# A change to a kernel

A Trainium2 kernel in raw Bass. Each change is traced through the code before it is run; then its result is given, and at the end why.

## The inputs

From the reference program:

~~~python
D_MODEL = 1024
BATCH = 1
SEQ = 512
DEPTH = 2
N_MIXERS = 2
MIX_WIDTH = D_MODEL
X_WIDTH = D_MODEL // 4
N_X_HEADS = 4
X_HEAD_DIM = X_WIDTH // N_X_HEADS
SEQ_MIX_WIDTH = MIX_WIDTH - X_WIDTH
LIN_HEAD_DIM = 128
N_LIN_HEADS = SEQ_MIX_WIDTH // LIN_HEAD_DIM
CONV_WIDTH = 4
CHUNK = 64
SB_HEAD_DIM = 64
N_SB_HEADS = SEQ_MIX_WIDTH // SB_HEAD_DIM
SB_BLOCK = 128
N_MEM = 256
D_FF = 4 * D_MODEL
EPS = 1e-6
N_A_LAYERS = (DEPTH + 1) // 2
N_B_LAYERS = DEPTH // 2
IN_A = 4 * SEQ_MIX_WIDTH + 2 * N_LIN_HEADS + X_WIDTH
IN_B = 3 * SEQ_MIX_WIDTH + X_WIDTH
DEPTH_2 = 1
MEM_LEN = 256
POOL_WIDTH = D_MODEL // 2
POOL_WINDOWS = (2, 4, 8, 16)
POOL_GROUPS = len(POOL_WINDOWS)
POOL_GROUP_WIDTH = POOL_WIDTH // POOL_GROUPS
DIFF_HEADS = 4
DIFF_HEAD_DIM = 64
DIFF_V_DIM = 2 * DIFF_HEAD_DIM
Q_WIDTH = DIFF_HEADS * 2 * DIFF_HEAD_DIM
ATTN_WIDTH = DIFF_HEADS * DIFF_V_DIM
MIX_WIDTH_2 = POOL_WIDTH + ATTN_WIDTH
Q_BLOCK = 128
ROPE_THETA = 10000.0
CROSS_HEADS = 4
NORM_EPS = 1e-6
def setup_inputs(seed=0):
    out = dict(first_inputs(seed))
    for name, value in second_inputs(seed + 1).items():
        if name != "x":
            out[name + "_2"] = value
    return out
def setup_inputs(seed=0):
    import zlib
    import numpy as np
    out = dict(_drawn_inputs(seed))
    spreads = {}
    factors = {'mem_norm': 3.485,
     'dt_bias_a': 8.0,
     'g_mix_2': 8.0,
     'pool_scale_2': 8.0,
     'lambda_q1_2': 8.0,
     'lambda_k1_2': 8.0,
     'lambda_q2_2': 4.113,
     'lambda_k2_2': 8.0,
     'g_subln_2': 34.511,
     'g_cross_2': 8.0,
     'g_mem_2': 8.0,
     'g_mlp_2': 16.411,
     'g_final_2': 8.03}
    for name, (base, spread) in spreads.items():
        noise = np.random.default_rng([zlib.crc32(name.encode()), seed]).standard_normal(out[name].shape)
        drawn = base * np.exp(spread * noise) if base else spread * noise
        out[name] = jnp.asarray(drawn.astype(out[name].dtype))
    for name, factor in factors.items():
        out[name] = (out[name] * factor).astype(out[name].dtype)
    return out
~~~

## The kernel

This version passes the check below. Parts that the changes do not touch are left out, as marked.

~~~python
import numpy as np
import concourse.bass as bass
from concourse import mybir
from contextlib import ExitStack
F32 = mybir.dt.float32
F32R = mybir.dt.float32r
ALU = mybir.AluOpType
ACT = mybir.ActivationFunctionType
AX = mybir.AxisListType
P = 128
S = 512
D = 1024
KD = D // P
# ... lines 14 to 19 left out
UC = 256
# ... lines 21 to 31 left out
U0, NU, KIND = {}, {}, []
for _name, _n, _kind in PHASES:
    U0[_name], NU[_name] = len(KIND), _n
# ... lines 35 to 37 left out
R0 = {name: u - KEY_UNITS * (u > KEYS) for name, u in U0.items()}
del KIND[KEYS:KEYS + KEY_UNITS]
RING = len(KIND)
EMPTIED = {k: [2 * KIND[:u].count(k) for u in range(RING + 1)] for k in ("act", "dve")}
SPLITS = ["mem", "A.in", "A.mix", "A.mlp", "B.in", "B.mix", "B.mlp", "C.in", "mem2", "C.mix", "C.cross", "C.att", "C.mlp"]
# ... lines 43 to 63 left out
SB_ALL = 1280
# ... lines 65 to 70 left out
emptied_act emptied_dve eps first0 first1 first2 first3 gate_silu gated gc_mm hh hi hi0 hl kb kq_mm kr_mm kv_t kv_tr l2sq
l2ss lam lam_act lo load0 load1 lo0 lt lv_p lv_x lv_y lv_yc ma_exp ma_max ma_nm ma_o ma_out ma_p
ma_pt ma_ri ma_s ma_tr mem2_in mem_in0 mem_in1 mem_in2 mem_in3 mixed o_mm ob_mm late_in ors ort osq oss out_dma
out_ready ow par_in gains_in pool_mm pool_s pool_z qd rcnt_in rk rope_cos rope_done rope_in
df_b rows_in rows_tr rq rs rsc rv sb_z sb_half sb_keep sb_beta sb_first sb_scan sb_w sb_t sb_at sb_o
# ... lines 76 to 80 left out
def program(nc, ws, xt_in, memt_in, memt2_in, par_in, con_in, rope_in, rcnt_in, out):
    ctx = ExitStack()
    with ctx:
        def sb(name, shape, dt=F32, scope=ctx, align=32):
            return scope.enter_context(nc.sbuf_tensor(name, shape, dt, align_bytes=align))
        sems = {}
        for name in SEMAPHORES.split():
# ... lines 88 to 113 left out
        HL = sb("HL", [P, KD, S], F32R, align=2048)
        HH = sb("HH", [P, KD, S], F32R)
        XT = sb("XT", [P, KD, S])
        STG = [sb(f"STG{i}", [P, KD, UC]) for i in range(2)]
        WH = [sb(f"WH{i}", [P, KD, UC], F32R) for i in range(2)]
        WL = [sb(f"WL{i}", [P, KD, UC], F32R) for i in range(2)]
# ... lines 120 to 133 left out
        PS = ctx.enter_context(nc.psum_tensor("PS", [P, 8, 512], F32))
# ... lines 135 to 148 left out
        with ExitStack() as sc:
# ... lines 150 to 162 left out
            TMP = [[sb(f"TMP{i}_{j}", [P, S], scope=sc) for j in range(3)] for i in range(2)]
# ... lines 164 to 177 left out
        with ExitStack() as sc:
# ... lines 179 to 183 left out
            KEEP0 = sb("KEEP0", [P, SB_ALL + 4], scope=sc)
            ABUF = sb("ABUF", [P, SB_ALL], scope=sc)
# ... lines 186 to 201 left out
        YF = Y[:, :, :].rearrange("p k n -> p (k n)")
# ... lines 203 to 209 left out
        KEEP = [KEEP0[:, 0:SB_ALL + 1], YF[:, SB_ALL:2 * SB_ALL + 1]]
        BETA = [YF[:, 0:SB_ALL], YF[:, 2 * SB_ALL + 4:3 * SB_ALL + 4]]
        AWT = ABUF
        FIRST = SQ[:, :, :].rearrange("p k n -> p (k n)")[:, 0:513]
        DP0 = [YF[:, 0:SB_ALL], HIGH_END[:, 0:SB_ALL]]
        DP1 = LOW_END[:, 0:SB_ALL]
        HEAD_SQ = [t[:, SB_ALL:SB_ALL + S] for t in (YF, HIGH_END, LOW_END)] + [SQ[:, 3, :]]
# ... lines 217 to 222 left out
        KEY_WL = [KEY_WL0, HL[:, 4:8, :].rearrange("p a (c n) -> p (a c) n", c=2)]
# ... lines 224 to 242 left out
        ROWS_HI = YF[0:64, 0:384]
# ... lines 244 to 263 left out
        def segments(name):
            u, n = R0[name], NU[name]
# ... lines 266 to 287 left out
            return DF_OFF[b] + (0 if c == 0 else 256 if b == 1 else 1536)
        def sums_done(n):
            return SUMS.index(n) + 1
        def bcast_done(n):
            return NORMS.index(n) + 1
        def copies_done(n):
            return sum(1 for x in NORMS[:bcast_done(n)] if x not in POSTS)
        def split_done(q, k):
            return 8 * SPLITS.index(q) + k + 1
        def added(m):
# ... lines 298 to 303 stand in the diff
        KEY_FIRST, KEY_EARLY = 2, 3
        PAIRED = ("A.mlp", "B.qk", "B.mlp", "C.u")
        VIDX = {"C.v": 0}
# ... lines 307 to 313 stand in the diff
        SB_SCORES, SB_TURNED = 2048, 0
        SB_PARTS = ((0, 512), (512, SB_ALL))
        SB_OUT = (7, 3)
        SB_ROWS = (((3, 512), (0, 128)), ((2, 384), (1, 256)))
        def row_at(c, h, x):
            wide, narrow = SB_ROWS[c][0][1], SB_ROWS[c][1][1]
            return (0, wide)[x] if h == 0 else (wide + 2 * narrow, wide + narrow)[x]
        def sb_at(c, h, t, j):
            return row_at(c, h, 0 if t == SB_ROWS[c][0][0] else 1) + j * P
        block = ctx.enter_context(nc.Block())
        @block.sync
        def _(sp):
# ... lines 326 to 330 left out
            sp.wait_ge(sems["lo"], 1)
            sp.dma_start(STG[0][:, :, :].rearrange("p k n -> p (k n)"), ws[2]).then_inc(sems["load0"], 16)
            sp.dma_start(CON[:, :], con_in).then_inc(sems["const_in"], 16)
            sp.wait_ge(sems["lo"], 2)
# ... lines 335 to 337 left out
            for first, end, skip in ((2, KEYS // 2, 0), (KEYS // 2, RING // 2, KEY_UNITS)):
                with sp.Fori(first, end) as i:
                    for j in range(2):
                        sp.wait_ge(sems["lo"], lin(j - 1, 2, i))
# ... lines 342 to 349 left out
        def _(pool):
# ... lines 351 to 368 left out
            def split_lo(u):
                place = PAIRED.index([name for name in PAIRED if R0[name] + 1 == u][0])
                pool.wait_ge(sems["hi0"], KD // 2 + 1 + place)
                pool.wait_ge(sems["lo"], u)
                pool.tensor_tensor(WL[u % 2][:, 0:4, :], STG[u % 2][:, 0:4, :], WH[u % 2][:, 0:4, :].bitcast(F32), ALU.subtract)
                pool.wait_ge(sems["hi"], u + 1)
                pool.tensor_tensor(WL[u % 2][:, 4:8, :], STG[u % 2][:, 4:8, :], WH[u % 2][:, 4:8, :].bitcast(F32), ALU.subtract)\
                    .then_inc(sems["lo"], 1)
# ... lines 377 to 379 left out
            def load_keys(r):
# ... lines 381 to 383 left out
                if r % 2 == 0:
                    mix = "AB"[r // 2] + ".mix"
                    pool.wait_ge(sems["hh"], split_done(mix, KD - 1))
                    pool.wait_ge(sems["hl"], split_done(mix, KD - 1))
# ... lines 388 to 400 left out
            def level_masks(g):
                for lv in range(6):
                    for e in range(3):
                        if lv == 0:
                            pool.wait_ge(sems["lt"], 3 * g + e + 1)
                        elif lv == 2:
                            pool.wait_ge(sems["lv_x"], 18 * g + e + 1)
                        elif lv > 2:
# ... lines 409 to 467 left out
        def _(pe):
            I_ = con("ident")
            def mm(o, l, r, start, stop, **kw):
                return pe.matmul(o, l, r, start=start, stop=stop, **kw)
            def sum_tokens(name, nt=NB, between=None):
# ... lines 473 to 484 left out
                if between:
                    between()
# ... lines 487 to 501 left out
            def product(u, i, step, xh, xl, split=None, between=None, tiles=2, ready="hl", halfway=None, beside=None,
                        order=range(KD), behind=None):
                s = u % 2
                pe.wait_ge(sems["lo"], lin(u + 1, step, i))
                def step_k(j, k, n):
                    bank = PS[:, 2 * s + j, :]
                    wh, wl = WH[s][:, k, j * P:(j + 1) * P], WL[s][:, k, j * P:(j + 1) * P]
                    mm(bank, wh, xh[:, k, :], n == 0, False)
                    mm(bank, wh, xl[:, k, :], False, False)
                    return mm(bank, wl, xh[:, k, :], False, n == KD - 1)
                if split is not None:
                    wait_bank(u, 0, i, step)
                    wait_bank(u, 1, i, step)
                    for n, k in enumerate(order):
                        if halfway and n == KD // 2:
                            halfway()
                        pe.wait_ge(sems[ready], split(n))
                        for j in range(2):
                            last = step_k(j, k, n)
                            if n == KD - 1:
                                last.then_inc(sems["tile"], 1)
                        if behind:
                            behind(n)
                    return
                for j in range(tiles):
                    wait_bank(u, j, i, step)
                    for k in range(KD):
                        last = step_k(j, k, k)
                        if beside and k < KD - 1:
                            beside(8 * j + k)
                    last.then_inc(sems["tile"], 3 - tiles)
                    if between and j == 0:
                        between()
                    if beside:
                        beside(8 * j + KD - 1)
            def projection(name, split=None, norm=None, after=None, halfway=None, order=range(KD), behind=None, x=(HH, HL)):
                def fn(u, i, step):
                    r = u - R0[name]
                    first = r == 0 and i is None
                    if first and name in PAIRED:
                        return product_pair(u, split)
                    if first and name == "C.out":
                        return out_between_heads(u, last_apply)
                    if r == 1 and name in PAIRED:
                        return
                    product(u, i, step, x[0], x[1],
                            split=(lambda k: split_done(split, k)) if first and split else None,
                            between=(lambda: spread_tokens(norm)) if norm and r == 1 and i is None else None,
                            tiles=1 if name == "A.bg" else 2, halfway=halfway if first else None, order=order,
                            behind=behind if first else None)
                    if norm and first:
                        sum_tokens(norm)
                    if after and r:
                        after(r - 1)
                run_phase(pe, name, fn)
                if after:
                    after(NU[name] - 1)
            def product_pair(u, q):
                pe.wait_ge(sems["lo"], u + 1)
# ... lines 561 to 563 left out
                def of_hi(v, j, k):
                    bank = PS[:, 2 * (v % 2) + j, :]
                    wh, wl = WH[v % 2][:, k, j * P:(j + 1) * P], WL[v % 2][:, k, j * P:(j + 1) * P]
                    mm(bank, wh, HH[:, k, :], k == 0, False)
                    mm(bank, wl, HH[:, k, :], False, False)
                def of_lo(v, j, k):
                    bank = PS[:, 2 * (v % 2) + j, :]
                    last = mm(bank, WH[v % 2][:, k, j * P:(j + 1) * P], HL[:, k, :], False, k == KD - 1)
                    if k == KD - 1:
                        last.then_inc(sems["tile"], 1)
                for k in range(KD):
                    pe.wait_ge(sems["hh"], split_done(q, k))
                    of_hi(u, 0, k)
                    of_hi(u, 1, k)
                    if k == 0:
                        pe.wait_ge(sems["lo"], u + 2)
                    of_hi(u + 1, k % 2, k // 2)
                    pe.wait_ge(sems["hl"], split_done(q, k))
# ... lines 582 to 591 left out
            def memory_rows(u, xh, xl, split=None):
                s = u % 2
                if u == 0:
                    for k in range(KD):
                        if k < KD - 2:
                            pe.wait_ge(sems["lo0"], k // 2 + 1)
                        else:
                            pe.wait_ge(sems["lo"], 1)
                        pe.wait_ge(sems["hl"], split_done(split, k))
                        for t in range(MB):
                            bank = early_bank(0, t)
                            xs = slice(t * P, (t + 1) * P)
                            mm(bank, xh[:, k, xs], WH[0][:, k, :], k == 0, False)
                            mm(bank, xl[:, k, xs], WH[0][:, k, :], False, False)
                            last = mm(bank, xh[:, k, xs], WL[0][:, k, :], False, k == KD - 1)
# ... lines 607 to 612 left out
                else:
                    pe.wait_ge(sems["lo"], u + 1)
                for t in range(MB):
# ... lines 616 to 619 left out
                    for k in range(KD):
                        if split is not None and t == 0:
                            pe.wait_ge(sems["hl"], split_done(split, k))
                        if u == 1 and (t, k) == (0, 4):
                            pe.wait_ge(sems["lo"], 2)
                        mm(bank, xh[:, k, xs], WH[s][:, k, :], k == 0, False)
                        mm(bank, xl[:, k, xs], WH[s][:, k, :], False, False)
                        last = mm(bank, xh[:, k, xs], WL[s][:, k, :], False, k == KD - 1)
                    last.then_inc(sems["tile"], 1)
            def value_rows(u, beside):
                s, r = u % 2, u - R0["B.v"]
                pe.wait_ge(sems["lo"], u + 1)
                for t in range(NB):
# ... lines 633 to 635 left out
                    elif t % 2 == 0 and p < 3:
                        pe.wait_ge(sems["emptied_dve"], emptied("dve", R0["B.memq"], p - 1))
                    elif t % 2 == 0 and p < 5:
                        pe.wait_ge(sems["emptied_act"], emptied("act", R0["B.v"] + (p - 3) // 2, (p - 3) % 2))
                    elif t % 2 == 0:
# ... lines 641 to 643 left out
                    for k in range(KD):
                        mm(bank, HH[:, k, xs], WH[s][:, k, :], k == 0, False)
                        mm(bank, HL[:, k, xs], WH[s][:, k, :], False, False)
                        last = mm(bank, HH[:, k, xs], WL[s][:, k, :], False, k == KD - 1)
# ... lines 648 to 650 left out
            def memory_beside(a, q, k, v, places, ready):
# ... lines 652 to 661 left out
                def turn(i):
                    pe.wait_ge(sems["ma_p"], 8 * a + i + 1)
                    if i % 2:
                        pe.wait_ge(sems["ma_pt"], 8 * a + i)
                    elif i:
                        pe.wait_ge(sems["ma_out"], 4 * a + i // 2)
                    for b in range(2):
                        for m in range(MB):
                            last = pe.transpose(PS[:, tbank, m * MEM + b * P:m * MEM + (b + 1) * P],
                                                HALF[i % 2][:, b * MEM + m * P:b * MEM + (m + 1) * P], I_)
                    last.then_inc(sems["ma_tr"], 1)
# ... lines 673 to 681 left out
                def step(n):
                    for i in range(8):
                        if n == places["every"] * i + places["scores"]:
                            scores(i)
                        if n == places["every"] * i + places["turn"]:
                            turn(i)
# ... lines 688 to 690 left out
            def cross_attention(q, k, v):
# ... lines 692 to 703 left out
                def turn(h):
                    e = h % 2
                    pe.wait_ge(sems["ma_p"], 16 + h + 1)
                    for b in range(NB):
                        for m in range(MB):
                            last = pe.transpose(PS[:, head_bank(h) + m, b * P:(b + 1) * P],
                                                PROB[e][:, b * MEM + m * P:b * MEM + (m + 1) * P], I_)
                    last.then_inc(sems["ma_tr"], 1)
# ... lines 712 to 720 left out
                for h in range(4):
                    if h + 2 < 4:
                        scores(h + 2)
                    turn(h)
# ... lines 725 to 739 left out
            def mlp(L):
# ... lines 741 to 746 left out
                for r in range(2 if name in PAIRED else 0, n4):
                    product(ub + r, None, 0, xh, xl, split=(lambda k: split_done(name, k)) if r == 0 else None,
                            between=(lambda: spread_tokens(name)) if r == 1 else None)
                    if r == 0:
                        sum_tokens(name)
                with pe.Fori(0, QUARTERS - 1) as q:
                    for r in range(n4):
                        product(ub + 4 + r, q, 8, uh, ul, ready="ul",
                                split=(lambda k: lin(32 * L + k + 1, 8, q)) if r == 0 else None)
                    for r in range(n4):
                        product(ub + 8 + r, q, 8, xh, xl)
                for r in range(n4):
                    product(ub + 28 + r, None, 0, uh, ul, ready="ul",
                            split=(lambda k: 32 * L + 24 + k + 1) if r == 0 else None)
            def memory_keys(r, n0, n1):
                wl, last = KEY_WL[r % 2], None
                for n in range(n0, n1):
# ... lines 764 to 767 left out
                    last = mm(out, wl[:, k, c], KXH[:, k, :], False, k == KD - 1)
                return last
            def finish_post(name):
# ... lines 771 to 777 left out
                sum_tokens(name, between=first_keys)
# ... lines 779 to 787 left out
            def delta_net():
# ... lines 789 to 838 left out
                def invert(g, between, behind):
                    for lv in range(1, 6):
# ... lines 841 to 844 left out
                        between(lv)
# ... lines 846 to 983 left out
                    last = pe.transpose(PS[:, bank, b * P:(b + 1) * P], NRM[:, 1, c:c + 1].to_broadcast([P, P]), I_)
                last.then_inc(sems["ob_mm"], 1)
            def norms_beside(n):
                if n == 0:
                    pe.wait_ge(sems["t1"], 3)
                    norm_sums(1, 4)
                if n == 1:
                    norm_rows(3, 3)
                    norm_rows(4, 4)
# ... lines 993 to 998 stand in the diff
                    wh, wl = WH[v % 2][:, k, j * P:(j + 1) * P], WL[v % 2][:, k, j * P:(j + 1) * P]
                    mm(bank, wh, HH[:, k, :], n == 0, False)
                    mm(bank, wh, HL[:, k, :], False, False)
                    last = mm(bank, wl, HH[:, k, :], False, n == KD - 1)
                    if n == KD - 1:
                        last.then_inc(sems["tile"], 1)
                pe.wait_ge(sems["lo"], u + 2)
                for n in range(KD):
                    pe.wait_ge(sems["hl"], split_done("A.mix", n))
# ... lines 1008 to 1013 left out
                for v in range(u + 2, u + NU["A.out"]):
                    product(v, None, 0, HH, HL)
            def stick_scores(n):
                g, c = n // 2, n % 2
                if n:
                    pe.wait_ge(sems["sb_beta"], n)
                for h, bank in ((0, 1), (1, 2), (0, 0), (1, 1)):
                    if (h, bank) == (1, 1):
                        pe.wait_ge(sems["sb_half"], n + 1)
                    hs = slice(64 * h, 64 * h + 64)
                    for x, (t, w) in enumerate(SB_ROWS[c]):
                        o = row_at(c, h, x)
                        a, b = max(o, 512 * bank), min(o + w, 512 * bank + 512)
                        if a < b:
                            last = mm(PSF[:, SB_SCORES + a:SB_SCORES + b], QB[hs, g, t * P:(t + 1) * P], KB[hs, g, a - o:b - o],
                                      True, True, skip_group_check=True)
# ... lines 1030 to 1038 stand in the diff
                        else:
                            pe.wait_ge(sems["emptied_act"], emptied("act", R0["B.v"] + 2, 0))
                        for o in range(*SB_PARTS[h], P):
                            last = pe.transpose(PSF[:, SB_TURNED + o:SB_TURNED + o + P], BETA[n % 2][:, o:o + P], I_)
                        last.then_inc(sems["sb_t"], 1)
                def apply(n):
                    g, c = n // 2, n % 2
                    pe.wait_ge(sems["sb_at"], 2 * n + 2)
                    if n == 2:
                        pe.wait_ge(sems["emptied_act"], emptied("act", R0["B.v"] + 2, 1))
                    if c == 0 and g >= 2:
                        pe.wait_ge(sems["hl"], split_done("B.mix", g))
                    for i, (t, j) in enumerate(SB_BLOCKS[c]):
                        for h in range(2):
                            o = sb_at(c, h, t, j)
                            last = mm(PS[64 * h:64 * h + 64, SB_OUT[g % 2], t * P:(t + 1) * P], VB[:, g, j, 64 * h:64 * h + 64],
# ... lines 1055 to 1066 stand in the diff
                        pe.wait_ge(sems["df_exp"], 8 * h)
                    for c, b in ((0, 1), (1, 3), (0, 3), (1, 2), (0, 2), (1, 0), (0, 0), (1, 1)):
                        if b == 1 and c:
                            pe.wait_ge(sems["df_b"], h + 1)
                        last = mm(PSF[:, score_at(c, b):score_at(c, b) + DF_WID[b]], QC[64 * c:64 * c + 64, h, b * P:(b + 1) * P],
                                  KC[64 * c:64 * c + 64, h, 0:DF_WID[b]], True, True)
                        if b == 1:
                            last.then_inc(sems["df_s" if c else "df_b"], 1)
                def pooled(g):
                    pe.wait_ge(sems["pool_z"], g + 1)
# ... lines 1077 to 1079 left out
                def memory_part(r, t):
# ... lines 1081 to 1083 left out
                    if t == 0:
                        pe.wait_ge(sems["lo"], u + 1)
                        if r:
                            pe.wait_ge(sems["emptied_act"], emptied("act", u - 1, 1))
                    for k in range(KD):
                        if r == t == 0:
                            pe.wait_ge(sems["hl"], split_done("mem2", k))
                        mm(out, MH2[:, k, c], WH[s][:, k, :], k == 0, False)
                        mm(out, ML2[:, k, c], WH[s][:, k, :], False, False)
                        last = mm(out, MH2[:, k, c], WL[s][:, k, :], False, k == KD - 1)
                    last.then_inc(sems["tile"], 1)
                def turn(h, r):
                    n = 3 * h + r
                    if n:
                        pe.wait_ge(sems["df_at"], n)
                    for j in ((0,), (1, 3), (2,))[r]:
                        for b in range(j, NB):
                            o = SB_OFF[j] + (b - j) * P - 512 * r
                            last = pe.transpose(PS[:, 7, o:o + P], DP0[h % 2][:, DF_OFF[b] + j * P:DF_OFF[b] + (j + 1) * P], I_)
                    last.then_inc(sems["df_tr"], 1)
# ... lines 1104 to 1112 left out
                def last_gates(u):
                    pe.wait_ge(sems["lo"], u + 1)
                    for j in range(2):
                        pe.wait_ge(sems["mixed"], 3 + j)
                        for k in range(KD):
                            wh, wl = WH[u % 2][:, k, j * P:(j + 1) * P], WL[u % 2][:, k, j * P:(j + 1) * P]
                            mm(PS[:, 6 + j, :], wh, HH[:, k, :], k == 0, False)
                            mm(PS[:, 6 + j, :], wh, HL[:, k, :], False, False)
                            last = mm(PS[:, 6 + j, :], wl, HH[:, k, :], False, k == KD - 1)
# ... lines 1122 to 1132 left out
                product(ug, None, 0, HH, HL)
                product(ug + 1, None, 0, HH, HL, between=lambda: pooled_pair(0))
                sum_tokens("mem2", MB)
                product(ug + 2, None, 0, HH, HL, between=lambda: pooled_pair(2))
# ... lines 1137 to 1141 left out
                for h in range(3):
# ... lines 1143 to 1145 left out
                    turn(h, 0)
                    memory_part(h + 1, 0)
                    turn(h, 1)
                    apply(h, 0)
                    memory_part(h + 1, 1)
                    turn(h, 2)
# ... lines 1152 to 1156 left out
            def out_between_heads(u, apply):
# ... lines 1158 to 1164 left out
                def tile_k(k):
                    pe.wait_ge(sems["hl"], split_done("C.mix", k))
                    for j in range(2):
                        bank = PS[:, 2 * (u % 2) + j, :]
                        wh, wl = WH[u % 2][:, k, j * P:(j + 1) * P], WL[u % 2][:, k, j * P:(j + 1) * P]
                        mm(bank, wh, HH[:, k, :], k == 0, False)
                        mm(bank, wh, HL[:, k, :], False, False)
                        last = mm(bank, wl, HH[:, k, :], False, k == KD - 1)
# ... lines 1173 to 1187 left out
                pe.wait_ge(sems["lo"], u + 1)
# ... lines 1189 to 1227 left out
            projection("A.qkv", split="A.in", norm="A.in", halfway=lambda: turn_keys(1))
            projection("A.memq")
            projection("A.bg")
# ... lines 1231 to 1259 left out
            for r in range(NU["A.gate"]):
                product(R0["A.gate"] + r, None, 0, HH, HL, between=lambda: beside_gate(2 * r),
# ... lines 1262 to 1268 left out
            projection("B.qk", split="B.in", norm="B.in")
            projection("B.memq")
            memory_b = memory_beside(1, lambda h: MQB[(h % 2) * 64:(h % 2) * 64 + 64, h // 2, :],
                                     lambda h: KT_MEM[1][(h % 2) * 64:(h % 2) * 64 + 64, h // 2, :],
                                     lambda h, m: V_MEM[1][:, m, h * 64:h * 64 + 64], VALUE_PLACES,
                                     lambda: pe.wait_ge(sems["emptied_dve"], emptied("dve", R0["B.memq"], 1)))
            def beside_values(n):
                memory_b(n)
                if n in STICK_PLACES:
# ... lines 1278 to 1285 stand in the diff
            projection("C.u", split="C.in", norm="C.in")
            projection("C.qk")
            projection("C.v", after=turn_values("C.v"))
            last_apply = layer_c_mixer()
            projection("C.out")
            projection("C.cq", split="C.cross", norm="C.cross", x=(UPH, UPL))
            pe.wait_ge(sems["ck"], 2 * KEY_UNITS)
            cross_attention(lambda h, c: CQ[:, 2 * h + c, :], lambda h, c: CK[:, KEY_AT[h] + c, :],
                            lambda h, c, m: CV[:, m, h * 256 + c * P:h * 256 + (c + 1) * P])
            pe.wait_ge(sems["hl"], split_done("C.att", 5))
            projection("C.co", split="C.att")
# ... lines 1297 to 1300 left out
        def _(act):
            def A(o, i, f, **kw):
                return act.activation(o, i, f, **kw)
            def split_hi(u, i=None, step=0):
# ... lines 1305 to 1308 left out
                A(WH[s][:, :, :], STG[s][:, :, :], ACT.Copy).then_inc(sems["hi"], 1)
            def split_hi_half(u, half):
# ... lines 1311 to 1316 left out
                A(WH[s][:, ks, :], STG[s][:, ks, :], ACT.Copy).then_inc(sems["hi" if half else "hi0"], 1)
            def square(name, k, src, n=S):
# ... lines 1319 to 1321 left out
                elif m >= 4:
                    act.wait_ge(sems["sqa"], added(m - 4))
                A(SQ[:, m % 4, 0:n], src, ACT.Square).then_inc(sems["sq"], 1)
            def operand(q, sums, src, gain, ready, used=None, hh=HH, n=S, k0=0, k1=KD):
# ... lines 1326 to 1329 left out
                    A(hh[:, k, 0:n], src[:, k, 0:n], ACT.Copy, scale=par(gain, k)).then_inc(sems["hh"], 1)
# ... lines 1331 to 1337 left out
            def units(name, norm=None, evac=None, behind=None, post=None):
                def fn(u, i, step):
                    first = u == R0[name] and i is None
                    if post and u == R0[name] + NU[name] - 1:
# ... lines 1342 to 1424 left out
                        act.wait_ge(sems["keys_x"], 16 * (L + 1))
                        for k in range(KD):
                            A(KXH[:, k, :], KEY_X[:, k, :], ACT.Copy, scale=par("g_mem", k)).then_inc(sems["key_hi"], 1)
                        key_weights(2 * L)
                return fn
            def key_tiles(r):
                act.wait_ge(sems["key_mm"], r + 1)
                A(CK[:, KEY_AT[r]:KEY_AT[r] + 2, :].rearrange("p f n -> p (f n)"), PS[:, 7, :], ACT.Copy).then_inc(sems["ck"], 1)
            def out_tile(name, sums):
# ... lines 1434 to 1440 stand in the diff
            def x_new(name, k):
                act.wait_ge(sems["x_new"], 8 * POSTS.index(name) + k + 1)
            def half_soft(a, i):
                sbank, e = MEM_BANKS[a][0], i % 2
                act.wait_ge(sems["ma_nm"], 8 * a + i + 1)
                if i >= 2:
                    act.wait_ge(sems["ma_tr"], 8 * a + i - 1)
                for b in range(2):
                    A(HALF[e][:, b * MEM:(b + 1) * MEM], PS[:, sbank, b * MEM:(b + 1) * MEM], ACT.Exp, scale=64 ** -0.5,
                      bias=MST[:, e, 1, b:b + 1], accum_out=MST[:, e, 2, b:b + 1]).then_inc(sems["ma_exp"], 1)
            def half_turned(a, i):
                act.wait_ge(sems["ma_tr"], 8 * a + i + 1)
# ... lines 1453 to 1468 left out
            def cross_attention(scale):
                def soft(h):
                    e = h % 2
                    act.wait_ge(sems["ma_nm"], 16 + h + 1)
                    if h >= 2:
                        act.wait_ge(sems["ma_tr"], 16 + h - 1)
# ... lines 1475 to 1477 left out
                def turned(h):
                    e = h % 2
                    act.wait_ge(sems["ma_tr"], 16 + h + 1)
# ... lines 1481 to 1499 left out
            def mix_hi(q, k, src):
                A(HH[:, k, :], src, ACT.Copy).then_inc(sems["hh"], 1)
            def delta_net():
# ... lines 1503 to 1580 left out
                for n, k in enumerate((6, 7, 0, 1, 2)):
                    if n >= 2:
                        act.wait_ge(sems["gated0"], n - 1)
                    mix_hi("A.mix", k, QKV[:, k, :] if k < NT else CX[:, k - NT, :])
                squares(1)
                roots(1)
                for k in (3, 4, 5):
                    act.wait_ge(sems["gated"], k - 2)
                    mix_hi("A.mix", k, QKV[:, k, :])
            def stick_parts(n):
                e = n % 2
                act.wait_ge(sems["sb_z"], n + 1)
                if n >= 2:
                    act.wait_ge(sems["sb_w"], 2 * n - 2)
                z = PSF[:, SB_SCORES:SB_SCORES + SB_ALL]
                A(KEEP[e][:, 0:SB_ALL], z, ACT.Sigmoid, scale=-1.0).then_inc(sems["sb_keep"], 1)
                if n >= 2:
                    act.wait_ge(sems["sb_t"], 2 * n - 2)
                A(BETA[e], z, ACT.Sigmoid).then_inc(sems["sb_beta"], 1)
# ... lines 1600 to 1604 left out
                        act.wait_ge(sems["sb_o"], n)
                    A(AWT[:, a:b], PSF[:, SB_TURNED + a:SB_TURNED + b], ACT.Copy).then_inc(sems["sb_at"], 1)
            def stick_breaking():
                for n in range(12):
                    if n + 1 < 12:
                        stick_parts(n + 1)
                    stick_turned(n)
                    if n == 2:
                        for k in (6, 7):
                            mix_hi("B.mix", k, MO[:, k - NT, :])
                    if n % 2 == 0 and n >= 2:
                        pair_out(n // 2 - 1)
                    if n == 10:
                        split_hi(R0["B.out"] + 1)
                pair_out(NT - 1)
            def pair_out(g):
                act.wait_ge(sems["sb_o"], 2 * g + 2)
                A(HH[:, g, :], PS[:, SB_OUT[g % 2], :], ACT.Copy).then_inc(sems["hh"], 1)
# ... lines 1623 to 1629 left out
            def value_units(name, dst):
                turned = values(name, dst)
                for r in range(NU[name]):
# ... lines 1633 to 1635 left out
                turned(NU[name] - 1)
# ... lines 1637 to 1642 left out
            for k in range(0, KD, 2):
                act.wait_ge(sems[f"first{k // 2}"], 16)
                A(WH[0][:, k:k + 2, :], STG[0][:, k:k + 2, :], ACT.Copy).then_inc(sems["hi"] if k == KD - 2 else sems["hi0"], 1)
# ... lines 1646 to 1653 left out
            def stream_hi(k0, k1):
                act.wait_ge(sems[f"x_in{k0 // 4}"], 16)
                for k in range(k0, k1):
                    A(HH[:, k, :], XT[:, k, :], ACT.Copy, scale=par("pre_mix0", k)).then_inc(sems["hh"], 1)
# ... lines 1658 to 1705 left out
            def square_qk(t):
                if t >= 4:
                    act.wait_ge(sems["l2ss"], t - 3)
                elif t == 0:
# ... lines 1710 to 1735 left out
            def beside_memory(i):
# ... lines 1737 to 1739 left out
                elif i == 1:
                    decays_1()
                elif i == 2:
                    split_hi(R0["A.gate"] + 2)
                elif i == 3:
                    square_qk(6)
                    square_qk(7)
                elif i == 4:
                    square_qk(8)
                    square_qk(9)
                elif i == 5:
                    decays_2()
                    split_hi(R0["A.out"])
                elif i == 6:
# ... lines 1754 to 1757 left out
                elif i == 7:
# ... lines 1759 to 1785 left out
            def beside_memory(i):
                if i == 1:
                    value_tiles(0, 0)
                elif i == 2:
                    value_tiles(0, 1)
                elif i == 3:
                    split_hi(R0["B.v"] + 2)
                elif i == 4:
                    value_tiles(1, 0)
                elif i == 5:
# ... lines 1796 to 1804 stand in the diff
            value_tiles(2, 1)
            stick_breaking()
            A(WARM[:, :], EPST[:, :], ACT.Sqrt)
            units("B.out", evac=out_tile("B.out", "B.post"), post="B.post", behind=key_operand(1))
            operand("B.mlp", "B.mlp", XT, "pre_mlp1", lambda k: x_new("B.post", k), used=R0["B.mlp"])
            key_tiles(2)
            mlp(1)
            operand("C.in", "C.in", XT, "g_mix", lambda k: x_new("B.post2", k), used=R0["C.u"])
            key_tiles(3)
            units("C.u", norm="C.in")
# ... lines 1815 to 1837 left out
            def exponentials(h, c):
# ... lines 1839 to 1842 left out
                elif h >= 2:
# ... lines 1844 to 1848 left out
            def turned_weights(h, r):
# ... lines 1850 to 1852 left out
                n = SB_ALL - 1024 if r == 2 else 512
# ... lines 1854 to 1868 left out
            def head_operand(h):
                act.wait_ge(sems["df_g"], 2 * h + 2)
                mix_hi("C.mix", 4 + h, GC_[:, 4 + h, :])
# ... lines 1872 to 1875 left out
            for g in range(4):
                act.wait_ge(sems["mixed"], g + 1)
                mix_hi("C.mix", g, GC_[:, g, :])
# ... lines 1879 to 1905 left out
            for r in range(NU["C.out"]):
# ... lines 1907 to 1922 left out
        def _(dve):
# ... lines 1924 to 1927 left out
            def split_lo(u, i=None, step=0):
                s = u % 2
                dve.wait_ge(sems["hi"], lin(u + 1, step, i))
                tt(WL[s][:, :, :], STG[s][:, :, :], WH[s][:, :, :].bitcast(F32), ALU.subtract).then_inc(sems["lo"], 1)
            def operand_lo(q, src, gain, hh=HH, hl=HL, n=S, k0=0, k1=KD):
                for k in range(k0, k1):
                    dve.wait_ge(sems["hh"], split_done(q, k))
                    stt(hl[:, k, 0:n], src[:, k, 0:n], par(gain, k), hh[:, k, 0:n].bitcast(F32), ALU.mult, ALU.subtract)\
                        .then_inc(sems["hl"], 1)
# ... lines 1937 to 1939 left out
            def units(name, norm=None, evac=None, behind=None, post=False):
                def fn(u, i, step):
                    first = u == R0[name] and i is None
                    if norm and first:
                        if name in PAIRED:
                            dve.wait_ge(sems["lo"], u + 2)
# ... lines 1946 to 1954 left out
                    if not (norm and first) and u + 2 < RING and not (post and u == R0[name] + NU[name] - 1):
# ... lines 1956 to 1970 left out
            def mlp(L):
# ... lines 1972 to 1988 left out
                for r in range(4):
                    if r == 0:
                        if name in PAIRED:
                            dve.wait_ge(sems["lo"], ub + 2)
# ... lines 1993 to 2094 left out
            def mix_lo(q, n, src, k=None):
                k = n if k is None else k
                dve.wait_ge(sems["hh"], split_done(q, n))
                tt(HL[:, k, :], src, HH[:, k, :].bitcast(F32), ALU.subtract).then_inc(sems["hl"], 1)
            def delta_net():
# ... lines 2100 to 2188 left out
                def recur(g):
                    for b in range(NB):
                        i = 9 * g + 3 * (b - 1)
                        if b:
# ... lines 2193 to 2195 left out
                            if g and b < 3:
                                mix_lo("A.mix", b - 1, CX[:, b + 5 - NT, :], b + 5)
# ... lines 2198 to 2242 left out
                for q, k in enumerate((0, 1, 2)):
                    mix_lo("A.mix", 2 + q, QKV[:, k, :], k)
# ... lines 2245 to 2248 left out
            def stick_first():
                dve.memset(FIRST, 0.0).then_inc(sems["sb_first"], 1)
                dve.memset(KEEP[0][:, SB_ALL:SB_ALL + 1], 0.0).then_inc(sems["sb_first"], 1)
                dve.wait_ge(sems["sb_first"], 1)
                dve.tensor_copy(FIRST[:, 384:512], con("ident")).then_inc(sems["sb_first"], 1)
            def stick_breaking():
                def scan(n):
                    e, c = n % 2, n % 2
                    dve.wait_ge(sems["sb_keep"], n + 1)
                    for h in range(2):
                        for x, (t, w) in sorted(enumerate(SB_ROWS[c]), reverse=h == 1):
                            o = row_at(c, h, x)
                            keep = KEEP[e][:, o + 1:o + w + 1][:, ::-1]
                            dve.tensor_tensor_scan(keep, keep, FIRST[:, 513 - w:513][:, ::-1], 0.0, ALU.mult, ALU.max)\
                                .then_inc(sems["sb_scan"], 1)
                def weights(n):
                    e = n % 2
                    dve.wait_ge(sems["sb_beta"], n + 1)
                    for h in range(2):
                        a, b = SB_PARTS[h]
                        dve.wait_ge(sems["sb_scan"], 4 * n + 2 * h + 2)
# ... lines 2270 to 2280 stand in the diff
                            mix_lo("B.mix", q, MO[:, k - NT, :], k)
                    if n % 2 == 1 and n >= 3:
                        mix_lo("B.mix", g + 1, PS[:, SB_OUT[(g - 1) % 2], :], g - 1)
                    weights(n)
                split_lo(R0["B.out"] + 1)
                mix_lo("B.mix", NT + 1, PS[:, SB_OUT[(NT - 1) % 2], :], NT - 1)
            def vstage(name):
                def evac(u, i, step, j):
                    t = 2 * (u - R0[name]) + j
# ... lines 2290 to 2294 left out
            for k in range(0, KD, 2):
# ... lines 2296 to 2300 left out
                tt(WL[0][:, ks, :], STG[0][:, ks, :], WH[0][:, ks, :].bitcast(F32), ALU.subtract)\
                    .then_inc(sems["lo"] if k == KD - 2 else sems["lo0"], 1)
                operand_lo("mem", MX, "mem_norm", MH, ML, MEM, k, k + 2)
            for half in range(2):
# ... lines 2305 to 2309 left out
                tt(WL[1][:, ks, :], STG[1][:, ks, :], WH[1][:, ks, :].bitcast(F32), ALU.subtract)\
                    .then_inc(sems["lo" if half else "lo0"], 1)
# ... lines 2312 to 2380 left out
            def rows():
                dve.wait_ge(sems["sc_act"], 8)
                lo = ROWS_HI[32:64]
                sc(tt(lo.bitcast(F32R), PS[32:64, 5, P:4 * P], lo, ALU.subtract))
# ... lines 2385 to 2396 left out
            for r in range(NU["A.gate"]):
                u = R0["A.gate"] + r
                for i in ((0, 1, 2, 3), (4, 5, 6), (7,))[r]:
# ... lines 2400 to 2403 left out
                    elif i == 1:
                        decays_1()
                    elif i == 3:
                        decays_2()
                    elif i == 5:
# ... lines 2409 to 2418 left out
            for q, k in enumerate((3, 4, 5)):
                mix_lo("A.mix", 5 + q, QKV[:, k, :], k)
# ... lines 2421 to 2440 left out
            stick_breaking()
# ... lines 2442 to 2493 left out
            def top(h, c):
# ... lines 2495 to 2501 left out
                some = 1 if c else 3
                tt(first, first, con("causal_add").unsqueeze(1).to_broadcast([P, some, P]), ALU.add).then_inc(sems["df_mask"], 1)
# ... lines 2504 to 2558 left out
            for h in range(3):
# ... lines 2560 to 2562 left out
                mix_lo("C.mix", h, GC_[:, h, :])
                difference(h + 1)
            mix_lo("C.mix", 3, GC_[:, 3, :])
# ... lines 2566 to 2592 left out
            mix_lo("C.mix", 4, GC_[:, 4, :])
# ... lines 2594 to 2596 left out
            mix_lo("C.mix", 5, GC_[:, 5, :])
            head_gated(3)
            mix_lo("C.mix", 6, GC_[:, 6, :])
            mix_lo("C.mix", 7, GC_[:, 7, :])
            split_lo(R0["C.mem"] + 5)
            for r in range(NU["C.out"]):
# ... lines 2603 to 2624 left out
def kernel(**inputs):
# ... lines 2626 to 2632 left out
    def place(name, w, c0=0, r0=0, at=0, n=None):
        for r in range(NU[name] if n is None else n):
# ... lines 2635 to 2715 left out
~~~

## The check

Each version is built for the chip and then run in the instruction-level simulator with its race detector on. The run must end, and the outputs must be finite and agree with the reference within bounds. A version can fail by a data race, a semaphore race, a deadlock, NaN or inf, wrong values, a read of memory that it has not written, or a refusal by the build. The simulator fills memory that was never written with NaN and refuses most reads of bytes that still belong to an earlier tile.

## Change 1, to the kernel above

~~~diff
--- before.py
+++ after.py
@@ -298,6 +298,9 @@
             return ADD_BASE[m // 8] + max(m % 8, 1)
         def mlp_tiles(L):
             return (UPH, UPL, HH, HL) if L == 2 else (HH, HL, UPH, UPL)
+        OUT_EARLY = 5
+        def out_bank(name, u, j):
+            return PS[:, OUT_EARLY + j if u == R0["B.out"] else 2 * (u % 2) + j, :]
         def head_bank(h):
             return 4 * (h % 2) + (2 if h < 2 else 0)
         POSTS = ["A.post", "A.post2", "B.post", "B.post2"]
@@ -307,7 +310,7 @@
         MEM_BANKS = ((4, 7), (3, 7))
         GATE_PLACES = {"scores": 0, "turn": 8, "weigh": 12, "every": 5}
         VALUE_PLACES = {"scores": 1, "turn": 16, "weigh": 24, "every": 10}
-        STICK_PLACES = (62,)
+        STICK_PLACES = (62, 90)
         def value_bank(p):
             return (2, 0, 1, 2, 0, 3)[p]
         SB_BLOCKS = (((3, 0), (3, 1), (3, 2), (3, 3), (0, 0)), ((2, 0), (2, 1), (1, 0), (2, 2), (1, 1)))
@@ -993,6 +996,23 @@
                 if n == 2:
                     pe.wait_ge(sems["gated"], 1)
                     norm_rows(5, 5)
+            def out_beside_stick(u, order):
+                steps = [(k, j) for k in range(KD) for j in range(2)]
+                def some(count):
+                    for _ in range(count):
+                        n, j = steps.pop(0)
+                        if n == j == 0:
+                            pe.wait_ge(sems["lo"], u + 1)
+                            pe.wait_ge(sems["sb_beta"], 12)
+                        k, bank = order[n], PS[:, OUT_EARLY + j, :]
+                        pe.wait_ge(sems["hl"], split_done("B.mix", n))
+                        wh, wl = WH[u % 2][:, k, j * P:(j + 1) * P], WL[u % 2][:, k, j * P:(j + 1) * P]
+                        mm(bank, wh, HH[:, k, :], n == 0, False)
+                        mm(bank, wh, HL[:, k, :], False, False)
+                        last = mm(bank, wl, HH[:, k, :], False, n == KD - 1)
+                        if n == KD - 1:
+                            last.then_inc(sems["tile"], 1)
+                return some
             def out_beside_norms(u, order):
                 def step_k(v, j, n):
                     k, bank = order[n], PS[:, 2 * (v % 2) + j, :]
@@ -1030,9 +1050,11 @@
                     if (h, bank) == (0, 1):
                         last.then_inc(sems["sb_half"], 1)
                 last.then_inc(sems["sb_z"], 1)
-            def stick_breaking():
-                def turn(n):
+            def stick_breaking(out):
+                def turn(n, between=None):
                     for h in range(2):
+                        if between:
+                            between[h]()
                         pe.wait_ge(sems["sb_w"], 2 * n + h + 1)
                         if n:
                             pe.wait_ge(sems["sb_at"], 2 * n - 1 + h)
@@ -1055,12 +1077,16 @@
                                       AWT[:, o:o + P], i == 0 and c == 0, j == t, skip_group_check=True)
                     last.then_inc(sems["sb_o"], 1)
                 for n in range(12):
-                    if n + 1 < 12:
+                    if 0 < n < 11:
                         stick_scores(n + 1)
+                    if n == 11:
+                        out(2)
                     if n:
                         apply(n - 1)
-                    turn(n)
+                    turn(n, (lambda: out(2), lambda: out(1)) if n == 11 else None)
+                out(2)
                 apply(11)
+                out(7)
             def layer_c_mixer():
                 def scores(h):
                     if h:
@@ -1278,8 +1304,9 @@
                     stick_scores(STICK_PLACES.index(n))
             for r in range(NU["B.v"]):
                 value_rows(R0["B.v"] + r, beside_values)
-            stick_breaking()
-            projection("B.out", split="B.mix", order=(6, 7, 0, 1, 2, 3, 4, 5))
+            stick_breaking(out_beside_stick(R0["B.out"], (6, 7, 0, 1, 2, 3, 4, 5)))
+            for r in range(1, NU["B.out"]):
+                product(R0["B.out"] + r, None, 0, HH, HL)
             finish_post("B.post")
             mlp(1)
             finish_post("B.post2")
@@ -1434,7 +1461,7 @@
                 def evac(u, i, step, j):
                     k = 2 * (u - R0[name]) + j
                     act.wait_ge(sems["tile"], 2 * u + j + 1)
-                    bank = PS[:, 2 * (u % 2) + j, :]
+                    bank = out_bank(name, u, j)
                     square(sums, k, bank)
                     A(Y[:, k, :], bank, ACT.Copy).then_inc(sems["emptied_act"], 1)
                 return evac
@@ -1796,9 +1823,8 @@
                     value_tiles(1, 1)
                     split_hi(R0["B.out"])
                 elif i == 6:
+                    stick_parts(0)
                     value_tiles(2, 0)
-                elif i == 7:
-                    stick_parts(0)
             act.preload_act_table_set("natural_log_exp_and_others")
             act.wait_ge(sems["rsc"], sums_done("B.in"))
             memory_halves(1, MO, beside_memory)
@@ -2270,11 +2296,13 @@
                         tt(BETA[e][:, a:b], BETA[e][:, a:b], KEEP[e][:, a + 1:b + 1], ALU.mult)\
                             .then_inc(sems["sb_w"], 1)
                 split_lo(R0["B.out"])
-                dve.wait_ge(sems["ma_tr"], 16)
-                dve.memset(KEEP[1][:, SB_ALL:SB_ALL + 1], 0.0).then_inc(sems["sb_first"], 1)
-                dve.wait_ge(sems["sb_first"], 4)
+                dve.wait_ge(sems["sb_first"], 3)
                 for n in range(12):
                     g = n // 2
+                    if n == 1:
+                        dve.wait_ge(sems["ma_tr"], 16)
+                        dve.memset(KEEP[1][:, SB_ALL:SB_ALL + 1], 0.0).then_inc(sems["sb_first"], 1)
+                        dve.wait_ge(sems["sb_first"], 4)
                     scan(n)
                     if n == 3:
                         for q, k in enumerate((6, 7)):
~~~

### Trace

**Step 1. The diff, hunk by hunk.**
- `OUT_EARLY = 5`, `out_bank`: the two tiles of unit `R0["B.out"]` move to PSUM banks 5 and 6; other units keep `2*(u%2)+j`.
- `STICK_PLACES = (62, 90)`: `stick_scores(1)` is issued on PE inside the value rows, at place 90.
- `out_beside_stick`: new PE closure holding a list of (n, j) steps. It uses WH/WL[u%2], HH, HL, banks 5/6 and semaphores `lo`, `sb_beta`, `hl`, `tile`.
- `stick_breaking(out)`, `turn(n, between)`: the closure is called in pieces around n = 11, and the scores loop runs for `0 < n < 11`.
- Call site: `projection("B.out", ...)` is replaced by the pieces plus `product` for units 1 and up.
- ACT evac: reads `out_bank(name, u, j)`.
- ACT `beside_memory`: `stick_parts(0)` moves from i == 7 to i == 6, ahead of `value_tiles(2, 0)`.
- DVE: the `ma_tr` 16 wait and the memset of `KEEP[1]`'s last column move to n == 1; a wait `sb_first` 3 precedes the loop.

**Step 2. Banks 5 and 6 against the scores.** `SB_SCORES` = 2048 floats, so the scores occupy 2048..3327: banks 4, 5 and half of 6. Is the last read finished before the first output matmul? At n == j == 0 PE executes `pe.wait_ge(sems["sb_beta"], 12)`. In `stick_parts(11)` the KEEP sigmoid reads z, then the BETA sigmoid reads z and increments `sb_beta` to 12. ScalarE is strict FIFO, so both reads are behind that count. `stick_scores(11)` is issued at n = 10, earlier on PE. The turned blocks use 0..1279 (banks 0 to 2) and the results use banks 7 and 3. No overlap.

**Step 3. Scores loop.** The old loop issued scores 1..11 at n = 0..10. The new one issues 2..11 at n = 1..10, with 0 and 1 at places 62 and 90. The value rows have 3 x 4 x 8 = 96 places, if NU["B.v"] is 3 as `value_tiles(2, 1)` indicates, so 90 is reached. All twelve are issued once.

**Step 4. Can place 90 block for ever?** PE waits `sb_beta` 1 there. ACT gives it in `stick_parts(0)`, which needs `sb_z` 1 from place 62. ACT reaches i == 6 after `value_tiles(1, 1)`, whose last tile ends at place 63, and after soft or turned work of heads up to at most 7. `scores(7)` sits at 71 and `turn(7)` at 86, both before 90. The order inside `memory_halves` is left out, but an i == 6 call should need nothing of `weigh(7)` at 94. No cycle is visible.

**Step 5. Does `stick_parts(1)` overwrite live memory-head data?** `sb_z` 2 now precedes `weigh(7)` at 94. ACT runs `value_tiles(2, 1)` before `stick_breaking()`, and that needs the tiles finishing at place 95, after `weigh(7)` in PE order; matmuls complete in program order. The early writes by `stick_parts(0)` go to KEEP0 and YF[0:1280]. Where HALF lies is left out, so that overlap cannot be judged from the print.

**Step 6. DVE memset.** `stick_first` gives `sb_first` 3 (two memsets and a copy), which covers FIRST and KEEP[0]'s end column before `scan(0)`. `KEEP[1]`'s column is written at n == 1 before `scan(1)`, after `ma_tr` 16, and is fenced by `sb_first` 4. ACT writes only columns 0..1279 of it. Sound.

**Step 7. `hl` waits of the new steps.** The DVE splits of B.mix come in the order q = 0, 1 (k = 6, 7) at n = 3, then q = 2..6 (k = 0..4) at n = 3, 5, 7, 9, 11, and q = 7 (k = 5) at the end. `order = (6, 7, 0, 1, 2, 3, 4, 5)` matches. The q = 6 split takes `PS[:, SB_OUT[0]]`, ready after apply(9); DVE issues it before weights(11). The steps placed before apply(11) reach only n = 3. No cycle from these waits.

**Step 8. Are all steps issued?** `steps = [(k, j) for k in range(KD) for j in range(2)]` holds 8 x 2 = 16 entries. The calls, by hand:
- n == 11 before apply(10): `out(2)`: (0,0), (0,1). Total 2.
- turn(11), h = 0: `out(2)`: (1,0), (1,1). Total 4.
- turn(11), h = 1: `out(1)`: (2,0). Total 5.
- after the loop: `out(2)`: (2,1), (3,0). Total 7.
- after apply(11): `out(7)`: (3,1), (4,0), (4,1), (5,0), (5,1), (6,0), (6,1). Total 14.

Could another call take the last two? `apply` and `turn` are fully visible between the printed lines and the diff and contain no further call. The closure is built in the argument of the single `stick_breaking(...)` call and has no other name. So (7,0) and (7,1) are never issued. The k = 5 product is missing from both tiles, and neither `then_inc(sems["tile"], 1)`, guarded by `n == KD - 1`, is ever issued.

**Step 9. Following the missing increments.** Let u = R0["B.out"]. Before it, `tile` is 2u. The pieces leave it at 2u. `product(u+1)` needs `lo` u+2, given by DVE's `split_lo(R0["B.out"] + 1)`, and raises `tile` to 2u+2. ACT's evac of unit u waits 2u+1 and 2u+2, so the next unit's counts release its reads of banks 5 and 6, whose sums lack one term. Those reads are still behind the banks' last issued matmuls, so this is no race.

Middle trip: `product(u+2)` raises the count to 2u+4, releasing evac of u+1. Last trip: D = 1024 outputs at 256 per unit make four units, and `product(u+3)` ends at 2u+6. ACT's evac of u+3 waits for 2(u+3)+1 = 2u+7 and then 2u+8.

**Step 10. Can anything later on PE raise `tile`?** The next PE work is `finish_post("B.post")`, with `sum_tokens(name, between=first_keys)`. The token sums consume squares of all eight tiles k = 0..7, and tiles 6 and 7 are squared only after ACT's `tile` wait. The printed part of `memory_keys` has no `tile` increment; some of `finish_post` is left out. The next `tile` producers are in `mlp(1)`, whose operand needs `x_new` of B.post, which needs those sums. ACT waits for PE and PE waits for ACT.

**Step 11. Weighing.** The bank move, the early scores and the memset all close on printed waits; only HALF's placement against `stick_parts(0)` stays unseen. The shortfall of 14 steps against 16 holds on every schedule. It would give wrong sums, but before any output exists `tile` remains two short and ACT stalls at the last B.out unit. Forecast: the run stops in a deadlock after layer B's output projection.

Verdict before the run: it deadlocks (chance of passing: 3 in 100).

### Result

The version failed with a data race.

~~~text
RaceCondition: Single-core race (core 0)
READ(HH) without proper synchronization with prior op WRITE(HH) which is Activation instruction #538, but this READ is only synchronized with Activation instructions through #537.
Prior Instruction I-10309 : ACT Activation wait:S[sb_o]>=12 out=[dt.float32r@HH_set+2560:[[4096, 128], [1, 512]]] in=[dt.float32@PS_set+1536:[[4096, 128], [1, 512]], 0, 1, 0] func=ActivationFunctionType.Copy  update:S[hh]++1
Current Instruction I-5212 :  PE Matmult out=[dt.float32@PS_set+1024:[[4096, 128], [1, 512]]] in=[dt.float32r@HH_set+2560:[[4096, 128], [1, 512]], dt.float32r@WH1_set+1280:[[2048, 128], [1, 128]]] start_tensor_calc=False stop_tensor_calc=False tile_size=(128, 128) tile_position=(0, 0) 
~~~

## Trying a fix

Step 8 found it: (7,0) and (7,1) are never issued, so `hl` 8 is never awaited. The message's PE read, `HH_set+2560`, is k = 5 in `product(R0["B.out"] + 1)`, unordered after `pair_out(5)`, Activation #538. The final call must supply both steps.

~~~diff
--- before.py
+++ after.py
@@ -1087,5 +1087,5 @@
                 out(2)
                 apply(11)
-                out(7)
+                out(9)
             def layer_c_mixer():
                 def scores(h):
~~~

The calls now issue 2 + 2 + 1 + 2 + 9 = 16 steps. Step (7,0) waits `hl` 8, which follows `hh` 8, so later units read a finished HH; both `tile` increments return. The steps follow `apply(11)`, so `sb_o` 12 precedes that wait and no cycle forms. The same wait covers bank 3, read by the last `mix_lo`, before unit u + 1 overwrites it. Likely remaining risk: a left-out user of banks 5 or 6 after the projection. Chance of passing: 91 in 100.

The patched version passed the check.

The run confirms the patched count; the version was not run on a chip. The patch cures the fault: both skipped steps return, with their `hl` waits and `tile` increments, and nothing of the change is given up. The try's "`hl` 8" and "`hh` 8" are wrong as counts: `split_done("B.mix", 7)` is 8 × 5 + 7 + 1 = 48. Its remark on left-out users of banks 5 and 6 was a guess; no run tested any hunk alone.

## Why change 1 failed

The later units call `product` without `split`, so they wait for neither `hh` nor `hl` and inherit their cover from the first unit's waits, earlier in PE order. Before the change, `projection("B.out", split="B.mix", ...)` made the first `product` issue all eight.

`lo` cannot stand in: `split_lo(R0["B.out"] + 1)` precedes the last `mix_lo`, whose `hl` increment follows its own wait on `hh` and so orders both HH and HL.

A chip (not run) would be harmed: engines order only through semaphores, by the Trainium skill's architecture overview. Even if timing hid the race, the code loses the k = 5 term and two `tile` increments.

The trace in hindsight. Step 8 found the short count. Step 9 then followed only the missing products and increments. It wrote that `product(u+1)` "needs `lo` u+2" and cleared ACT's reads of banks 5 and 6 with "so this is no race", without asking what orders HH and HL at k = 5 for that product.

Step 7 checked the `hl` waits for order and for cycles, not for what later readers inherit from them. Step 11 therefore forecast the stall and named no race, although the unordered read comes at the second unit, before ACT can stall at the last one. The stall was not reached in the failing run, and the patched version has neither fault.

To carry over. When a wait-carrying first unit is cut into counted pieces and later units run without waits, add up the pieces. For any step left out, list the waits it carried and the later reads that relied on them, as well as its products and increments.
